# A change to a kernel

A Trainium2 kernel in raw Bass. Each change is traced through the code before it is run; then its result is given, and at the end why.

## The inputs

From the reference program:

~~~python
D_MODEL = 2048
BATCH = 1
SEQ = 128
DEPTH = 1
DEC_BATCH = 1
DEC_SEQ = 512
PAST_LEN = 128
GRID_W = 64
NA_HEADS = 8
NA_HEAD_DIM = 64
NA_WIDTH = NA_HEADS * NA_HEAD_DIM
NA_WIN_ROWS = 8
NA_WIN_COLS = 16
SG_GROUPS = 4
SG_GROUP_DIM = 128
SG_WIDTH = SG_GROUPS * SG_GROUP_DIM
SG_CHUNK = 128
RW_HEADS = 16
RW_HEAD_DIM = 64
RW_WIDTH = RW_HEADS * RW_HEAD_DIM
DECAY_LORA = 64
AAA_LORA = 64
GATE_LORA = 128
N_EXPERTS = 16
D_EXPERT = 1024
CAPACITY_FACTOR = 2
N_MOD = 6
NORM_EPS = 1e-6
GN_EPS = 64e-5
IN_COLS = 3 * NA_WIDTH + 2 * SG_WIDTH + 3 * RW_WIDTH + DECAY_LORA + AAA_LORA + GATE_LORA
kernel_name = 'hybrid_diffusion_natten_sgu_rwkv7_ec_step'
_drawn_inputs = setup_inputs
def setup_inputs(seed: int = 0) -> dict:
    key = jax.random.key(seed)
    ks = iter(jax.random.split(key, 40))
    L, D = DEPTH, D_MODEL
    def nrm(shape, scale):
        return scale * jax.random.normal(next(ks), shape, jnp.float32)
    return {
        'x_prompt': nrm((BATCH, SEQ, D), 1.0),
        'x_sample': nrm((DEC_BATCH, DEC_SEQ, D), 1.0),
        'cache_k': nrm((DEC_BATCH, L, PAST_LEN, NA_HEADS, NA_HEAD_DIM), 1.0),
        'cache_v': nrm((DEC_BATCH, L, PAST_LEN, NA_HEADS, NA_HEAD_DIM), 1.0),
        'state_wkv': nrm((DEC_BATCH, L, 2, RW_HEADS, RW_HEAD_DIM, RW_HEAD_DIM), 1.0),
        'c': nrm((DEC_BATCH, D), 1.0),
        'c_ctx': nrm((D,), 1.0),
        'w_ada': nrm((L, D, N_MOD * D), 0.5 * D ** -0.5),
        'b_ada': nrm((L, N_MOD * D), 0.02),
        'g_pre_mix': 1.0 + nrm((L, D), 0.02),
        'g_post_mix': 1.0 + nrm((L, D), 0.02),
        'g_pre_ffn': 1.0 + nrm((L, D), 0.02),
        'g_post_ffn': 1.0 + nrm((L, D), 0.02),
        'w_in': nrm((L, D, IN_COLS), D ** -0.5),
        'na_rpb': nrm((L, NA_HEADS, 2 * NA_WIN_ROWS - 1, 2 * NA_WIN_COLS - 1), 0.1),
        'sg_gain': 1.0 + nrm((L, SG_WIDTH), 0.02),
        'sg_w': nrm((L, SG_GROUPS, SG_CHUNK, SG_CHUNK), SG_CHUNK ** -0.5),
        'sg_b': 1.0 + nrm((L, SG_GROUPS, SG_CHUNK), 0.02),
        'rw_w0': jax.random.uniform(next(ks), (L, 2, RW_WIDTH), jnp.float32, -5.0, 0.0),
        'rw_w2': nrm((L, 2, DECAY_LORA, RW_WIDTH), 0.1 * DECAY_LORA ** -0.5),
        'rw_a0': nrm((L, 2, RW_WIDTH), 0.1),
        'rw_a2': nrm((L, 2, AAA_LORA, RW_WIDTH), 0.5 * AAA_LORA ** -0.5),
        'rw_g2': nrm((L, GATE_LORA, RW_WIDTH), GATE_LORA ** -0.5),
        'rw_kk': 0.85 + nrm((L, RW_WIDTH), 0.02),
        'rw_ka': 1.0 + nrm((L, RW_WIDTH), 0.02),
        'rw_rk': nrm((L, RW_HEADS, RW_HEAD_DIM), 0.1),
        'rw_ln_w': 1.0 + nrm((L, RW_WIDTH), 0.02),
        'rw_ln_b': nrm((L, RW_WIDTH), 0.02),
        'w_out': nrm((L, D, D), D ** -0.5),
        'w_router': nrm((L, D, N_EXPERTS), D ** -0.5),
        'w_gate': nrm((L, N_EXPERTS, D, D_EXPERT), D ** -0.5),
        'w_up': nrm((L, N_EXPERTS, D, D_EXPERT), D ** -0.5),
        'w_down': nrm((L, N_EXPERTS, D_EXPERT, D), D_EXPERT ** -0.5),
    }
def setup_inputs(seed=0):
    import zlib
    import numpy as np
    out = dict(_drawn_inputs(seed))
    spreads = {}
    factors = {'g_post_mix': 2.748,
     'g_post_ffn': 8.0,
     'na_rpb': 4.195,
     'sg_gain': 4.995,
     'sg_b': 3.567,
     'rw_w2': 6.546,
     'rw_kk': 3.505,
     'rw_ln_w': 4.347,
     'rw_ln_b': 8.0}
    for name, (base, spread) in spreads.items():
        noise = np.random.default_rng([zlib.crc32(name.encode()), seed]).standard_normal(out[name].shape)
        drawn = base * np.exp(spread * noise) if base else spread * noise
        out[name] = __import__('jax').numpy.asarray(drawn.astype(out[name].dtype))
    for name, factor in factors.items():
        out[name] = (out[name] * factor).astype(out[name].dtype)
    return out
~~~

## The kernel

This version passes the check below. Parts that the changes do not touch are left out, as marked.

~~~python
from contextlib import ExitStack
import itertools
import numpy as np
import concourse.bass as bass
from concourse import mybir
F32 = mybir.dt.float32
ALU = mybir.AluOpType
ACT = mybir.ActivationFunctionType
AX_X = mybir.AxisListType.X
P = 128
D = 2048
KD = D // P
TP, TS = 128, 512
T = TP + TS
NT = T // P
GRID_W, NAH, DH = 64, 8, 64
NAW = NAH * DH
SGG = 4
RW = 1024
NPAIR = RW // P
CK = 64
NCK = T // CK
NCP = TP // CK
NE, DE = 16, 1024
# ... lines 25 to 38 left out
    def link(self, ins):
        self.n += 1
        ins.then_inc(self.sem, 1)
        self.eng.wait_ge(self.sem, self.n)
# ... lines 43 to 46 left out
def block_modulation(nc, c, c_ctx, w_ada, b_ada, g_pre, vectors, rpb, x_prompt, x_sample, w_in, ident_d, par_d,
                     ident, cond_t, table, hT, gsc, shift, ring_in, w_got, spare):
    NB, TILES = 8, 4
# ... lines 50 to 52 left out
    NR_ALL = NV + 3 * KD
# ... lines 54 to 56 left out
    with ExitStack() as ctx:
        def sb(name, shape):
            return ctx.enter_context(nc.sbuf_tensor(name, shape, F32))
        def sem(name):
            return nc.alloc_semaphore(name)
# ... lines 62 to 66 left out
        vrow, par = sb("ada_vrow", [NR_ALL, P]), sb("ada_par", [P, NR_ALL])
# ... lines 68 to 99 left out
        def _(pool):
            nc.gpsimd.memset(table[:], NEG).then_inc(filled, 1)
            nc.gpsimd.memset(ident[:], 0.0).then_inc(ident_made, 1)
# ... lines 103 to 107 left out
            pool.dma_start(ident_d, ident[:]).then_inc(ident_out, 16)
# ... lines 109 to 113 left out
        def _(act):
# ... lines 115 to 123 left out
            act.dma_start(par_d, par[:, 0:NV]).then_inc(par_out, 16)
# ... lines 125 to 137 left out
        def _(pe):
            pe.wait_ge(silu_done, 1)
            pe.wait_ge(ident_made, 2)
            pe.transpose(turn[:, 0:2 * KD], cond_s[:], ident[0:2 * KD, 0:2 * KD]).then_inc(cond_turned, 1)
            pe.wait_ge(cond_ready, 2)
            pe.wait_ge(vec_in, 16 * (len(vectors) + 2))
            pe.transpose(turn[:, 2 * KD:2 * KD + NR_ALL], vrow[:], ident[0:NR_ALL, 0:NR_ALL]).then_inc(par_turned, 1)
# ... lines 145 to 168 left out
        def _(dve):
# ... lines 170 to 175 left out
            nc.vector.tensor_copy(par[:], turn[:, 2 * KD:2 * KD + NR_ALL]).then_inc(par_ready, 1)
# ... lines 177 to 203 left out
def recurrence_constants(nc, ch, consts, join):
    mask, half, kept, reset, halves = consts
# ... lines 206 to 240 left out
def block_projection(nc, w_in, w_ada, b_ada, cond, table, ident, hT, gsc, shift, ring, w_got, bias_d, mod_d, z_d, v_d,
# ... lines 242 to 249 left out
    NST = 3
    SPECIAL = {4: (v_d, 0), 5: (v_d, 1), 8: None, 9: None}
    SPEC = sorted(SPECIAL)
    GATES, KEYS, FIRST_AT = (8, 9), (14, 15, 16, 17), 21
# ... lines 254 to 262 left out
    SEQ_OF = {what: i for i, what in enumerate(SEQ)}
# ... lines 264 to 288 left out
    with ExitStack() as ctx:
        def sb(name, shape):
            return ctx.enter_context(nc.sbuf_tensor("pj_" + name, shape, F32))
        def sem(name):
            return nc.alloc_semaphore("pj_" + name)
# ... lines 294 to 301 left out
        gcol, par, blk, eps = sb("gcol", [P, SGG]), sb("par", [P, 72]), sb("blk", [P, P]), sb("eps", [P, 2])
# ... lines 303 to 313 left out
        mac, made, m_summed, m_added = (sem(n) for n in ("mac", "made", "msum", "madded"))
# ... lines 315 to 327 left out
        def _(sp):
# ... lines 329 to 343 left out
            sp.wait_ge(made, 2)
            for b in range(NBLK):
                if b == 6:
# ... lines 347 to 349 left out
                    sp.dma_start(par[:], par_d).then_inc(small_in, 16)
                if b in GATES_IN:
# ... lines 352 to 356 left out
                    sp.dma_start(ut[:], z_d[ZU + 2 * n:ZU + 2 * n + 2].rearrange("g p t -> p g t")).then_inc(ut_in, 16)
# ... lines 358 to 380 left out
        def _(pool):
            nc.gpsimd.memset(ones[:], 1.0).then_inc(made, 1)
            nc.gpsimd.memset(m_rows[:], 0.0).then_inc(made, 1)
# ... lines 384 to 404 left out
            for i, (b, kind) in enumerate(SEQ):
# ... lines 406 to 411 left out
                elif b not in SPECIAL:
                    pool.wait_ge(c11, b + 1)
                    pool.wait_ge(c12, b + 1)
                    pool.dma_start(z_d[ZROW[b]:ZROW[b] + 2].rearrange("g p t -> p g t"), stage[:, slot]).then_inc(out_sem[slot], 16)
# ... lines 416 to 433 left out
        def _(act):
            for k in range(0, KD, 2):
                nc.scalar.activation(hT[:, k, TP:T], hT[:, k, TP:T], ACT.Identity, scale=gsc[:, 1, k:k + 1], bias=shift[:, 1, k:k + 1])
                nc.scalar.activation(hT[:, k, 0:TP], hT[:, k, 0:TP], ACT.Identity, scale=gsc[:, 0, k:k + 1],
                                     bias=shift[:, 0, k:k + 1]).then_inc(h_act, 1)
# ... lines 439 to 450 left out
            def normalise_gates(b):
                n, flat = GATES.index(b), stage[:, SEQ_OF[(b, "rows")] % NST].rearrange("p a t -> p (a t)")
# ... lines 453 to 461 left out
            def normalise_keys(b):
# ... lines 463 to 467 left out
                for i in range(2):
                    nc.scalar.activation(side[:, i, :], stage[:, slot, i, :], ACT.Square, scale=par[:, 2 * n + i:2 * n + i + 1]).then_inc(key_squared, 1)
                for i in range(2):
                    act.wait_ge(key_summed, 2 * n + i + 1)
                    for h in range(2):
                        nc.scalar.activation(side[:, i, h * TH:(h + 1) * TH], bank(f"key{2 * i + h}", b)[:, 0:TH], ACT.Ln, bias=eps[:, 1:2]).then_inc(key_logged, 1)
                act.wait_ge(key_logged, 4 * n + 4)
                nc.scalar.activation(side[:], side[:], ACT.Exp, scale=-0.5).then_inc(key_rooted, 1)
            for b in range(NBLK):
# ... lines 477 to 479 left out
                if b - 1 in SPECIAL:
# ... lines 481 to 483 left out
                    flat = stage[:, i % NST].rearrange("p a t -> p (a t)")
# ... lines 485 to 602 left out
        def _(pe):
# ... lines 604 to 646 left out
            def mix(b):
                n, flat = GATES.index(b), stage[:, SEQ_OF[(b, "rows")] % NST].rearrange("p a t -> p (a t)")
# ... lines 649 to 665 left out
            def modulation_sums(g):
                free_bank("sum", g)
                pe.wait_ge(made, 2)
# ... lines 669 to 673 left out
            for b in range(NBLK):
# ... lines 675 to 700 left out
                    key_sums(b - 1, 1)
                product("p2", b, a_part(b, 0, 1), b_part(1, 0))
                if b == 0:
                    pe.wait_ge(t_ready, 4)
                product("p4", b, a_part(b, 1, 1), t4[:])
# ... lines 706 to 712 stand in the diff
    TILES = [1, 2, 3, 4, 0]
    PAIRS = [(p, t) for p in range(NP) for t in TILES]
    NPAIRS = len(PAIRS)
    HEADS = (slice(0, DH), slice(DH, P))
    BIASED = [(p, t, hh) for p, t in PAIRS for hh in range(2) if t]
    with ExitStack() as ctx:
        def sb(name, shape):
            return ctx.enter_context(nc.sbuf_tensor("at_" + name, shape, F32))
        def sem(name):
            return nc.alloc_semaphore("at_" + name)
        colmask, none = sb("colmask", [P, GRID_W]), sb("none", [P, TP])
        bias = sb("bias", [P, NB, T])
        pair_qk, vt, caches, _ = first_pair
        qt, ktile, ck, cv = pair_qk[:, 0:2], pair_qk[:, 2:4], caches[:, 0:2], caches[:, 2:4]
        kct, nk = sb("kct", [P, 2, P]), sb("nk", [P, 2, P])
        sc, pr, pt = sb("sc", [P, 2, T]), sb("pr", [P, 2, T]), sb("pt", [P, 2, T])
# ... lines 729 to 732 left out
        made, bias_ready, q_ready, pre_turned, kct_ready = (sem(n) for n in ("made", "biasrdy", "qready", "preturned", "kctr"))
        pair_in = (first_in, sem("pairin1"))
        bias_in = [sem(f"biasin{i}") for i in range(NB)]
        scored, maxed, negd, expd, turned_x, turned_y, cx, cy, pvd, rcd, scaled, ott, otc = (sem(n) for n in
            ("scored", "maxed", "negd", "expd", "turnedx", "turnedy", "cx", "cy", "pvd", "rcd", "scaled", "ott", "otc"))
        o_out, new_out = (sem("oout0"), sem("oout1")), (sem("newout0"), sem("newout1"))
        pch_sem = sem("pch")
        block = ctx.enter_context(nc.Block())
        toep = dram_ap(bias_d, GRID_W - 1, [[GRID_W * W2, NAH * NR], [W2 - 1, GRID_W], [1, GRID_W]])
# ... lines 742 to 747 left out
        def _(sp):
            def load_pair(p):
                s, cols = p % 2, slice(p * P, (p + 1) * P)
                if p >= 2:
                    sp.wait_ge(pvd, 5 * (p - 1))
                    sp.wait_ge(q_ready, p - 1)
                    sp.wait_ge(new_out[s], 32 * (p // 2))
                for dst, src in ((qt[:, s], z_d[ZQ + p]), (ktile[:, s], z_d[ZK + p]), (vt[:, s], v_d[:, :, cols].rearrange("t p c -> p t c")),
                                 (ck[:, s], cache_k[:, cols]), (cv[:, s], cache_v[:, cols])):
                    sp.dma_start(dst, src).then_inc(pair_in[s], 16)
            def load_bias(n):
# ... lines 759 to 761 left out
                for r2 in range(2):
                    row = (2 * p + hh) * NR + (GR - 1) - 2 * (t - 1) - r2
                    sp.dma_start(bias[r2 * GRID_W:(r2 + 1) * GRID_W, n % NB, 0:TS].rearrange("c (r k) -> c r k", k=GRID_W),
                                 toep[row:row + GR].rearrange("r c k -> c r k")).then_inc(bias_in[n % NB], 16)
            for p in range(NP):
                for n in range(8 * p, 8 * p + 8):
                    load_bias(n)
                    if n == 8 * p + (7 if p == 0 else 4) and p + 1 < NP:
                        if p == 0:
                            for stored in z_stored:
                                sp.wait_ge(*stored)
                        load_pair(p + 1)
                if p == NP - 2:
                    begin_sync(sp)
        @block.gpsimd
        def _(pool):
# ... lines 778 to 787 stand in the diff
                rows = slice(r2 * GRID_W, (r2 + 1) * GRID_W)
                m = colmask[rows, 0:GRID_W - NAW_C]
                pch.link(nc.gpsimd.affine_select(out=m, in_=m, compare_op=ALU.is_ge, fill=NEG, base=half,
                                                 pattern=[[1, GRID_W - NAW_C]], channel_multiplier=-1))
# ... lines 792 to 798 stand in the diff
                pool.dma_start(new_v[:, p * P:(p + 1) * P], vt[:, p % 2, 0, :]).then_inc(new_out[p % 2], 16)
            def store_o(p):
                pool.wait_ge(otc, 5 * (p + 1))
                pool.dma_start(o_d[p], ot[:, p % 2]).then_inc(o_out[p % 2], 16)
            for p in range(NP):
                for i in range(8):
                    n = 8 * p + i
                    pool.wait_ge(bias_in[n % NB], 32 * (n // NB + 1))
                    b3 = bias[:, n % NB, 0:TS].rearrange("p (r k) -> p r k", k=GRID_W)
# ... lines 808 to 812 left out
                    if i == 5 and p + 1 < NP:
                        scale_q(p + 1)
# ... lines 815 to 818 left out
        def _(pe):
# ... lines 820 to 825 left out
            def prepare(p):
                s = p % 2
                pe.wait_ge(pair_in[s], 80 * (p // 2 + 1))
                pe.transpose(X[:, 0:P], ck[:, s], ident[:])
                pe.transpose(X[:, P:2 * P], ktile[:, s, 0:TP], ident[:]).then_inc(pre_turned, 1)
            def scores(j):
# ... lines 832 to 834 left out
                pe.wait_ge(q_ready, p + 1)
# ... lines 836 to 843 left out
            def turn(v):
# ... lines 845 to 852 left out
                pe.transpose(Y[:, P:2 * P], pr[:, hh, 4 * P:5 * P], ident[:]).then_inc(turned_y, 1)
# ... lines 854 to 868 left out
            def turn_out(j):
                pe.wait_ge(scaled, j + 1)
                pe.transpose(ps_o[:, j % 2, P:2 * P], oq[:, j % 2].rearrange("p h d -> p (h d)"), ident[:]).then_inc(ott, 1)
# ... lines 872 to 892 left out
        def _(dve):
# ... lines 894 to 899 left out
            def maximum(v):
# ... lines 901 to 906 left out
                if t:
                    n = BIASED.index((p, t, hh))
                    dve.wait_ge(bias_ready, n + 1)
                    nc.vector.tensor_tensor_reduce(sc[:, hh, :], ps_s[:, hh, 0:T], bias[:, n % NB, :], 1.0, NEG, ALU.add, ALU.max, top).then_inc(maxed, 1)
                else:
                    nc.vector.tensor_tensor_reduce(sc[:, hh, TS:T], ps_s[:, hh, TS:T], none[:], 1.0, NEG, ALU.add, ALU.max, top).then_inc(maxed, 1)
# ... lines 913 to 919 left out
            def scale(j):
                dve.wait_ge(expd, 2 * j + 2)
                nc.vector.reciprocal(rc[:, j % 2, :], sm[:, j % 2, :]).then_inc(rcd, 1)
                dve.wait_ge(rcd, j + 1)
                dve.wait_ge(pvd, j + 1)
                if j >= 2:
# ... lines 926 to 933 stand in the diff
                take_turned(2 * j)
                if j + 1 < NPAIRS:
                    maximum(2 * j + 2)
                take_turned(2 * j + 1)
                if j + 1 < NPAIRS:
                    maximum(2 * j + 3)
# ... lines 940 to 945 stand in the diff
                j, hh = v // 2, v % 2
                c0 = 0 if PAIRS[j][1] else TS
                act.wait_ge(negd, v + 1)
                if v >= 2:
                    act.wait_ge(turned_y, v - 1)
                if j >= 2:
                    act.wait_ge(rcd, j - 1)
                nc.scalar.activation(pr[:, hh, c0:T], sc[:, hh, c0:T], ACT.Exp, bias=nmx[:, j % 2, hh:hh + 1],
# ... lines 954 to 957 left out
                    act.wait_ge(turned_x, long_units(v + 1))
                    nc.scalar.copy(pt[:, hh, 0:3 * P], ps_t[:, 0, 0:3 * P]).then_inc(cx, 1)
            def take_out(j):
                p, t = PAIRS[j]
                act.wait_ge(ott, j + 1)
# ... lines 963 to 968 stand in the diff
                take_turned(2 * j)
                take_turned(2 * j + 1)
                if j + 1 < NPAIRS:
                    exponent(2 * j + 2)
                if j:
# ... lines 974 to 977 left out
            begin_scalar(act)
    return [(o_out[i], 16 * (NP // 2)) for i in range(2)]
def rwkv_programs(nc, outer, z_d, kk_d, par_d, w2, a2, state, ident_d, o_raw_d, state_out, ffn_d, lb_d, tb_d, consts, first_pair, stage, rows_out):
# ... lines 981 to 983 left out
    NS, NQ = 4, 5
    HB, BC = CK // 2, NCK // 2
    SB = 8
    FIRST_LV, LAST_LV = 2, 4
    LEVELS = range(FIRST_LV, LAST_LV + 1)
# ... lines 989 to 993 left out
    def front_jobs(v):
        return [("w", 0, v), ("w", 1, v), ("a", 0, v), ("a", 1, v), ("s0", 0, v)] if v < NU else []
    def plan(u):
        w0, w1, a0, a1, s0 = front_jobs(u + 1) or [None] * 5
        now = u < NU
        sc = [("sc", b, u) if now else None for b in range(NCK // 2)]
# ... lines 1000 to 1003 left out
        items = [w0, a0, w1, a1, s0, "slot", "scan", sc[0], "slot", sc[1], "slot", sc[2], turn0, "slot", sc[3], turn1, "slot", lv["x", 0, 2], sc[4], "slot", lv["x", 1, 2], "slot", "removal",
# ... lines 1005 to 1042 left out
    def sb(name, shape):
        return outer.enter_context(nc.sbuf_tensor("rw_" + name, shape, F32))
    def sem(name):
        return nc.alloc_semaphore("rw_" + name)
    eye, par, pp = sb("eye", [P, DH]), sb("par", [P, 72]), sb("pp", [P, 10])
    mask, half, kept, reset, halves = consts
    xwa = sb("xwa", [P, T])
    wa2, sin = sb("wa2", [P, 2, 2, P]), sb("sin", [P, 2, 2, DH])
    rt, kt, vt, kk = sb("rt", [P, T]), sb("kt", [P, T]), sb("vt", [P, T]), sb("kk", [P, T])
# ... lines 1052 to 1059 left out
    s0, fo = pair_c[:, 0:2].rearrange("p c (h k) -> p (c h) k", k=DH), pair_c[:, 2:4].rearrange("p c (h k) -> p (c h) k", k=DH)
    moved = sem("moved")
    once_in, loads, loads_w = sem("once"), sem("loads"), [sem("loadsw" + str(k)) for k in range(2)]
    job, act_ev, dve_ev = sem("job"), sem("actev"), sem("dveev")
    par_ready = sem("parrdy")
    cs_done, pq_done, bk_done, ex_done, ec_done, halved, rb_done, bkp_done, pad_done = (sem(n) for n in
# ... lines 1066 to 1079 left out
    def sync_steps(sp):
        def load(p):
            for dst, row in ((kt, ZKC), (rt, ZR), (vt, ZV)):
                sp.dma_start(dst[:], z_d[bass.ds(row + p, 1)].rearrange("o p t -> p (o t)")).then_inc(loads, 16)
            sp.dma_start(kk[:], kk_d[bass.ds(p, 1)].rearrange("o p t -> p (o t)")).then_inc(loads, 16)
# ... lines 1085 to 1090 left out
    def gpsimd_steps(pool):
# ... lines 1092 to 1094 left out
        def front(v):
# ... lines 1096 to 1099 left out
            nc.gpsimd.tensor_tensor(hc[:], c3(cs[:])[:, :, CK - 1], halves[:], ALU.mult).then_inc(pq_done, 1)
            pool.wait_ge(pq_done, 3 * v + 1)
            nc.gpsimd.tensor_tensor(c3(pq[:]), c3(cs[:]), hc[:].unsqueeze(2).to_broadcast([P, NCK, CK]), ALU.subtract).then_inc(pq_done, 1)
            pool.wait_ge(pq_done, 3 * v + 2)
            nc.gpsimd.tensor_tensor(qq[:], pq[:], sg[:], ALU.subtract).then_inc(pq_done, 1)
# ... lines 1105 to 1122 left out
    def tensor_steps(pe):
# ... lines 1124 to 1132 left out
        def front_job(key, bank):
# ... lines 1134 to 1137 left out
            if kind == "s0":
# ... lines 1139 to 1145 left out
    def scalar_steps(act):
        def front_empty(key, bank):
# ... lines 1148 to 1150 left out
            if kind == "w":
                if b == 0:
                    if u:
                        act.wait_ge(pq_done, 3 * u)
# ... lines 1155 to 1157 left out
                a = nc.scalar.activation(sg[:, cols], bank[:, 0:HALF], ACT.Tanh, scale=0.5, bias=pp[:, 5 + u % 2:6 + u % 2])
            elif kind == "a":
                a = nc.scalar.activation(ar[:, cols], bank[:, 0:HALF], ACT.Tanh, scale=0.5, bias=pp[:, 7 + u % 2:8 + u % 2])
            else:
                a = nc.scalar.copy(s0[:, u % 4, :], bank[:, 0:DH])
            a.then_inc(act_ev, 1)
# ... lines 1164 to 1170 stand in the diff
                dst, src, scale = e_in, (qq if v % 2 else pq), s
# ... lines 1172 to 1177 stand in the diff
            nc.scalar.activation(ec[:, v % NQ, :], hc[:], ACT.Exp, scale=-LAM).then_inc(ec_done, 1)
            act.wait_ge(ec_done, 2 * v + 1)
            act.wait_ge(act_ev, RANK[G["s0", 0, v]])
            c = ORDER[v % 2][NCP]
            nc.scalar.activation(s0e[:, v % NQ, :], s0[:, v % 4, :], ACT.Copy, scale=ec[:, v % NQ, c:c + 1]).then_inc(ec_done, 1)
        return front_empty, exponential, chunk_decays
    def vector_steps(dve):
        p9 = par[:].rearrange("p (v k) -> p v k", k=NPAIR)
        def scan(v):
            dve.wait_ge(shifted, v + 1)
            nc.vector.tensor_tensor_scan(cs[:], reset[:], sg[:], 0.0, ALU.mult, ALU.add).then_inc(cs_done, 1)
        def removal(v):
            dve.wait_ge(act_ev, RANK[G["a", 1, v]])
            dve.wait_ge(loads, (v // 2 + 1) * NLOAD)
            nc.vector.scalar_tensor_tensor(bb[:], ar[:], 1.0, kk[:], ALU.add, ALU.mult).then_inc(cs_done, 1)
        def scaled(which, v):
            dve.wait_ge(ex_done, 3 * v + 2)
            dve.wait_ge(bk_done, 2 * v + 2)
            dve.wait_ge(cs_done, 2 * v + 2)
            nc.vector.scalar_tensor_tensor(bk[:, v % 2, which * NCK:(which + 1) * NCK, :], c3((bb, kd)[which][:]), (0.5, 1.0)[which], c3(e_inv[:]),
                                           ALU.mult, ALU.mult).then_inc(bkp_done, 1)
        def scaled_a(v):
            dve.wait_ge(ex_done, 3 * v + 3)
            nc.vector.scalar_tensor_tensor(aq[:, v % NQ, :, 0, :], c3(kk[:]), -1.0, c3(e_ex[:]), ALU.mult, ALU.mult).then_inc(pad_done, 1)
        def vectors(p):
            nc.vector.tensor_scalar(pp[:, 0:9], p9[:, :, bass.ds(p, 1)].rearrange("p v o -> p (v o)"), 0.5, None, ALU.mult).then_inc(par_ready, 1)
            dve.wait_ge(par_ready, 2 * p + 1)
            nc.vector.tensor_scalar(pp[:, 9:10], pp[:, 1:2], -1.0, 1.0, ALU.mult, ALU.add).then_inc(par_ready, 1)
        def first_front():
            dve.wait_ge(act_ev, RANK[G["w", 1, 0]])
            nc.vector.tensor_scalar(sg[:], sg[:], 1.0, 1.0, ALU.add, ALU.mult).then_inc(shifted, 1)
            scan(0)
            dve.wait_ge(cs_done, 1)
            nc.vector.tensor_tensor(hc[:], c3(cs[:])[:, :, CK - 1], halves[:], ALU.mult).then_inc(pq_done, 1)
            dve.wait_ge(pq_done, 1)
            nc.vector.tensor_tensor(c3(pq[:]), c3(cs[:]), hc[:].unsqueeze(2).to_broadcast([P, NCK, CK]), ALU.subtract).then_inc(pq_done, 1)
            dve.wait_ge(pq_done, 2)
            nc.vector.tensor_tensor(qq[:], pq[:], sg[:], ALU.subtract).then_inc(pq_done, 1)
        return scan, removal, scaled, scaled_a, vectors, first_front
    def begin_sync(sp):
        load, load_w = sync_steps(sp)
        for rows in HEADS:
            sp.dma_start(eye[rows, :], ident_d[rows, rows]).then_inc(once_in, 16)
        sp.dma_start(par[:], par_d).then_inc(once_in, 16)
        sp.dma_start(xwa[:], z_d[ZX]).then_inc(once_in, 16)
        load_w(0)
        load(0)
        load_w(1)
# ... lines 1226 to 1231 stand in the diff
            return ctx.enter_context(nc.sbuf_tensor("rw_" + name, shape, F32))
        bktok = sb("bktok", [P, NS, 2 * NCK, DH])
        vtok = sb("vtok", [P, 3, NCK, DH])
        sc = sb("sc", [P, NS, NCK, 2, 2 * CK])
        blk, prod, comp = sb("blk", [2 * SB, 81 * SB]), sb("prod", [2 * SB, 12 * NCK]), sb("comp", [P, NCK, SB])
# ... lines 1237 to 1243 left out
        zero = rows_out[:].rearrange("p a t -> p (a t)")[:, 0:D // 2]
# ... lines 1245 to 1249 left out
        def _(sp):
# ... lines 1251 to 1258 left out
            def blocks_out(u):
                sp.wait_ge(dve_ev, RANK[G["sc", NCK // 2 - 1, u]])
                sp.wait_ge(moved, ZEROS + MOVED * u)
                for h in range(2):
                    sp.dma_start(lb_d[h, 0:CK * NCK * CK].rearrange("(s c t) -> s c t", s=CK, t=CK), sc[HEADS[h], u % NS, :, 0, 0:CK]).then_inc(moved, 16)
# ... lines 1264 to 1275 left out
            for u in range(NU):
                q = u // 2
                if u % 2 and q + 1 < NPAIR:
# ... lines 1279 to 1281 left out
                    sp.wait_ge(act_ev, max(RANK[G["s0", 0, u]], RANK[G["vt", 1, u - 1]]))
# ... lines 1283 to 1294 left out
        def _(pool):
# ... lines 1296 to 1300 left out
            for s in (*o_ev, *u_ev, osum_done, o_out, fo_out):
                pool.sem_inc(s, 1)
# ... lines 1303 to 1358 left out
        def _(pe):
            emptied, heads, front_job = tensor_steps(pe)
            def run_job(key):
# ... lines 1362 to 1365 left out
                if kind == "x":
                    lv = key[2]
                    pe.wait_ge(turned, 6 * u + 2 * (lv - FIRST_LV) + b + 1)
# ... lines 1369 to 1400 left out
            def stage(v, i, s):
# ... lines 1402 to 1407 left out
                if s == "pw":
                    if i == 0:
                        emptied([("bk", 2, v), ("vt", 1, v - v % 2), ("sc", NCK // 2 - 1, v)])
# ... lines 1411 to 1419 left out
                    heads(ov, vk, sc[:, n, c, 1, CK:2 * CK], i + 1 == NCK, False, skip_group_check=True)
                    mm = heads(wv, sc[:, n, c, 1, 0:CK], vk, True, i == 0)
# ... lines 1422 to 1431 left out
                    heads(uv, tw[:, n, c, :], wsb[:, k, :], True, True).then_inc(u_done[k], 1)
                else:
                    pe.wait_ge(u_ev[k], q + 2)
                    if i + 1 < NCK:
                        heads(zv, bktok[:, n, c, :], usb[:, k, :], False, True, skip_group_check=True)
                    heads(ov, usb[:, k, :], sc[:, n, c, 0, CK:2 * CK], False, True, skip_group_check=True).then_inc(z_done[k], 1)
# ... lines 1438 to 1444 stand in the diff
                run_job(key)
            for u, line in enumerate(LINES):
                if u == NU + 2:
                    emptied(JOBS[-R:])
                for item in line:
                    if item[0] == "seq":
# ... lines 1451 to 1453 left out
                    elif not isinstance(item, str):
                        spare_products(zo[:, 0], fillings.get(item, 0))
                        run_job(item)
        @block.scalar
        def _(act):
            front_empty, exponential, chunk_decays = scalar_steps(act)
            def empty(key):
                kind, b, u = key[0], key[1], key[-1]
                bank = rot[:, G[key] % R]
                if kind in ("w", "a", "s0"):
# ... lines 1464 to 1472 left out
            def halve(u, dst, c0, c1, other):
                act.wait_ge(dve_ev, RANK[G["sc", (c1 - 1) // 2, u]])
                if u:
                    act.wait_ge(job, G["x", 1, LAST_LV if other else LAST_LV - 1, u - 1] + 1)
                for h in range(2):
                    lt = sc[:, u % NS, c0:c1, 0, HB * h:HB * h + HB]
                    a = nc.scalar.activation(dst[:, c0:c1, HB * h:HB * h + HB], lt, ACT.Copy, scale=half[:, (h + other) % 2:(h + other) % 2 + 1])
# ... lines 1480 to 1528 left out
        def _(dve):
            scan, removal, scaled, scaled_a, vectors, first_front = vector_steps(dve)
            def turn(u, b):
                nc.vector.transpose(chunks(tm, b).rearrange("p c k -> p (c k)"), chunks(tt, b).rearrange("p c k -> p (c k)")).then_inc(turned, 1)
            def empty(key):
# ... lines 1534 to 1537 left out
                if kind == "sc":
                    nc.vector.tensor_tensor(sc[:, u % NS, 2 * b:2 * b + 2].rearrange("p c i n -> p (c i) n"), bank.rearrange("p (i n) -> p i n", n=2 * CK),
                                            mask[:, d:d + 1, :].to_broadcast([P, 4, 2 * CK]), ALU.mult).then_inc(dve_ev, 1)
# ... lines 1541 to 1555 left out
            def stage(v, i, s):
# ... lines 1557 to 1564 left out
                    dve.wait_ge(spread, decays_made(v))
                dve.wait_ge(z_done[k], q + 1)
                z, old = zo[:, k, 0:DH], ste[:, k, :]
                if i == NCP - 1:
                    nc.vector.scalar_tensor_tensor(fs[:, k, :], z, ec[:, r, c:c + 1], old, ALU.mult, ALU.add).then_inc(s_ready[k], 1)
                elif i == 0:
# ... lines 1571 to 1578 stand in the diff
            scaled(1, 0)
            scaled_a(0)
            for u, line in enumerate(LINES):
                if u % 2 and u + 1 < NU:
                    dve.wait_ge(bk_done, 2 * u + 2)
                    vectors(u // 2 + 1)
                for item in line:
# ... lines 1586 to 1591 left out
                    elif item == "scan":
                        scan(u + 1)
                    elif item == "removal":
                        removal(u + 1)
                    elif item in ("pad_b", "pad_k"):
                        scaled(("pad_b", "pad_k").index(item), u + 1)
                    elif item == "pad_a":
# ... lines 1599 to 1605 stand in the diff
    sp.dma_start(ring[:, slot, :], w_out[0, k * P:(k + 1) * P, :]).then_inc(ring_in[slot], 16)
def rwkv_output_programs(nc, ctx, z_d, o_raw_d, par_d, g2, o_d, mod_d, gains, cst_d, w_all, arena, ps, gr, mr):
    PARTS = (2, 4, 5)
    H, NB, FIRST, LAG = T // 2, 3, 5, 6
    def sb(name, shape):
        return ctx.enter_context(nc.sbuf_tensor("ro_" + name, shape, F32))
    def sem(name):
        return nc.alloc_semaphore("ro_" + name)
    def rows(place, first, n, width):
        flat = place.rearrange("p s d -> p (s d)")
        return flat[:, first:first + n * width].rearrange("p (n t) -> p n t", n=n)
    par, mean_w, eps = sb("par", [P, 72]), sb("mean_w", [P, P]), sb("eps", [P, 1])
# ... lines 1618 to 1628 left out
    par_in, sx_in, g2_in, made, sx_done = sem("parin"), sem("sxin"), sem("g2in"), sem("made"), sem("sx")
    o_in, rk_in, v_in = ([sem(f"{n}{p}") for p in range(NPAIR)] for n in ("oin", "rkin", "vin"))
    meaned, centred, squared, vard, rsd, rk_done, bonused, weighed, scaled, gated, done, out = (sem(n) for n in
        ("meaned", "centred", "squared", "vard", "rsd", "rk", "bonused", "weighed", "scaled", "gated", "done", "out"))
# ... lines 1633 to 1639 left out
    def sync_load(sp, p):
# ... lines 1641 to 1643 left out
        sp.dma_start(rt[:, p % NB, :], z_d[ZR + p]).then_inc(rk_in[p], 16)
        sp.dma_start(kt[:, p % NB, :], z_d[ZKC + p]).then_inc(rk_in[p], 16)
        sp.dma_start(vt(p), z_d[ZV + p]).then_inc(v_in[p], 16)
    def sync_constants(sp, i):
        if i == 0:
            sp.dma_start(par[:], par_d).then_inc(par_in, 16)
        elif i == 1:
            sp.dma_start(sx, z_d[ZX + 1]).then_inc(sx_in, 16)
        elif i == 2:
            sp.dma_start(g2s, g2[0]).then_inc(g2_in, 16)
    def gpsimd(pool):
# ... lines 1655 to 1657 left out
        def scale(q):
            pool.wait_ge(rsd, q + 1)
            pool.wait_ge(squared, q + 1)
            nc.gpsimd.tensor_tensor(o[:, q, :], o[:, q, :], rs[:, q, :], ALU.mult).then_inc(scaled, 1)
        def store(q):
            pool.wait_ge(done, q + 1)
            pool.dma_start(o_d[8 + q], o[:, q, :]).then_inc(out, 16)
# ... lines 1665 to 1692 left out
    def tensor_mean(pe, p):
        if p == 0:
            pe.wait_ge(made, 1)
# ... lines 1696 to 1699 left out
    def tensor_bonus(pe, p):
        pe.wait_ge(rk_done, p + 1)
        if p == 0:
            pe.wait_ge(made, 2)
# ... lines 1704 to 1722 left out
    def scalar(act):
# ... lines 1724 to 1726 left out
        def logarithm(q):
            act.wait_ge(vard, q + 1)
            nc.scalar.activation(two(rs[:, q, :]), even, ACT.Ln, bias=eps[:]).then_inc(logd, 1)
        def root(q):
            act.wait_ge(logd, q + 1)
            nc.scalar.activation(rs[:, q, :], rs[:, q, :], ACT.Exp, scale=-0.5).then_inc(rsd, 1)
        act.wait_ge(made, 1)
# ... lines 1734 to 1748 left out
    def vector(dve):
# ... lines 1750 to 1758 left out
        def finish_pair(q):
            dve.wait_ge(scaled, q + 1)
# ... lines 1761 to 1763 left out
            nc.vector.scalar_tensor_tensor(two(o[:, q, :]), two(o[:, q, :]), par[:, 32 + q:33 + q], gate_place(q), ALU.add, ALU.mult).then_inc(done, 1)
# ... lines 1765 to 1769 left out
        last.then_inc(made, 1)
        dve.wait_ge(made, 1)
# ... lines 1772 to 1774 left out
        last.then_inc(made, 1)
# ... lines 1776 to 1799 left out
def block_output_and_experts(nc, z_d, o_raw_d, par_d, g2, gains, o_d, w_out, w_all, res_in, ring_in, mod_d, cst_d, x_prompt, x_sample, w_router,
# ... lines 1801 to 1816 left out
    with ExitStack() as ctx:
        def sb(name, shape, dt=F32):
            return ctx.enter_context(nc.sbuf_tensor("oe_" + name, shape, dt))
        def sem(name):
            return nc.alloc_semaphore("oe_" + name)
        consts, ot = arena[:, 0:3], arena[:, 3:5].rearrange("p s (k t) -> p s k t", k=KD)
# ... lines 1823 to 1827 left out
        ident, wr, eps = sb("ident", [P, P]), sb("wr", [P, KD, NE]), sb("eps", [P, 1])
# ... lines 1829 to 1842 left out
        once, made, o_in, o1_in, w_used, bank_done = sem("once"), sem("made"), sem("oin"), sem("o1in"), sem("wused"), sem("bankdone")
# ... lines 1844 to 1874 left out
        def _(sp):
            def load_o(t):
                sp.wait_ge(w_used, (t - 1) * SLABS)
                sp.dma_start(ot[:, t % 2], o_d[:, :, ORDER[t] * P:(ORDER[t] + 1) * P].rearrange("k p t -> p k t")).then_inc(o_in, 16)
# ... lines 1879 to 1889 left out
            sp.dma_start(ot[:, 0, 0:HALF_K], o_d[0:HALF_K, :, ORDER[0] * P:(ORDER[0] + 1) * P].rearrange("k p t -> p k t")).then_inc(o_in, 16)
# ... lines 1891 to 1899 left out
            sp.dma_start(ident[:], ident_d).then_inc(once, 16)
            sp.dma_start(wr[:], w_router[0].rearrange("(k p) e -> p k e", p=P)).then_inc(once, 16)
            load_x(0)
            for n in range(RING, NT * SLABS):
# ... lines 1904 to 1911 left out
                if n == RING + 5:
                    sp.wait_ge(ro_bonused, NPAIR)
                    for i in range(2):
                        sp.dma_start(consts[:, i, :], const_rows(i, 1)).then_inc(rows_in[i], 16)
                if n == SLABS + 3:
                    sp.wait_ge(ro_done, NPAIR)
                    sp.dma_start(consts[:, 2, :], const_rows(2, 1)).then_inc(rows_in[2], 16)
# ... lines 1919 to 1946 left out
        def _(pool):
# ... lines 1948 to 1950 left out
            pool.dma_start(ot[:, 1], o_d[:, :, ORDER[1] * P:(ORDER[1] + 1) * P].rearrange("k p t -> p k t")).then_inc(o1_in, 16)
            for t in range(NT):
# ... lines 1953 to 1956 left out
                if t == NT - 2:
                    for i in range(3):
                        pool.dma_start(consts[:, i, :], const_rows(i, 0)).then_inc(rows_in_0[i], 16)
# ... lines 1960 to 1992 left out
        def _(pe):
# ... lines 1994 to 2007 left out
            def turn_back(t):
                pe.wait_ge(lt_made, t + 1)
                pe.transpose(ps[:, banks(t) + 1, 0:NE], lt[:], ident[0:NE, 0:NE]).then_inc(back, 1)
            def flip(t):
                pe.wait_ge(affd, t + 1)
                pe.transpose(ps[0:NE, banks(t) + 2, 0:P], af[:, t, :], ident[:]).then_inc(atd, 1)
            def sample_rows():
                pe.wait_ge(found, 1)
                pe.transpose(ps[0:CAPS, 7, 0:NE], row[:, 0:CAPS], ident[0:NE, 0:NE])
                pe.transpose(ps[:, 7, NE:2 * NE], twice_s[:], ident[0:NE, 0:NE]).then_inc(rows_turned, 1)
            def prompt_rows():
# ... lines 2019 to 2021 left out
                pe.transpose(ps[0:64, 3, 2 * NE:3 * NE], twice_p[:], ident[0:NE, 0:NE]).then_inc(rows_turned, 1)
# ... lines 2023 to 2108 left out
            for t in range(NT):
# ... lines 2110 to 2137 left out
                for h in range(4):
# ... lines 2139 to 2145 left out
                    if t == 0 and h == 0:
                        pe.wait_ge(once, 16 * 6)
                        pe.transpose(ps[:, 7, 0:4 * KD], crow[:], ident[0:4 * KD, 0:4 * KD]).then_inc(cturned, 1)
# ... lines 2149 to 2154 left out
            for step in range(2 * EARLY):
                j, kk = step // 2, step % 2
# ... lines 2157 to 2182 left out
        def _(act):
            ro_scalar(act)
            act.wait_ge(made, 1)
            nc.scalar.activation(dummy[:, 0:1], eps[:], ACT.Sqrt)
            def squares(t):
# ... lines 2188 to 2194 left out
                nc.scalar.activation(st[:, t, 5:6], st[:, t, 4:5], ACT.Sqrt, scale=1.0 / D, bias=eps[:]).then_inc(root1, 1)
# ... lines 2196 to 2199 left out
            for t in range(NT):
# ... lines 2201 to 2207 left out
                nc.scalar.activation(st[:, t, 10:11], st[:, t, 9:10], ACT.Sqrt, scale=1.0 / D, bias=eps[:]).then_inc(root2, 1)
# ... lines 2209 to 2214 left out
                nc.scalar.activation(af[:, t, :], lg[:], ACT.Exp, bias=afs[:, t, 1:2], accum_out=afs[:, t, 2:3]).then_inc(expd, 1)
# ... lines 2216 to 2254 left out
        def _(dve):
            link = Chain(dve, sem("dch")).link
            nc.vector.memset(eps[:], NORM_EPS).then_inc(made, 1)
# ... lines 2258 to 2266 left out
            dve.sem_inc(cmade, 1)
# ... lines 2268 to 2336 left out
            nc.vector.tensor_scalar(row[:, CAPS:M], at[:, CAPS:M], float(TS), None, ALU.add).then_inc(found, 1)
# ... lines 2338 to 2402 left out
def final_programs(nc, ctx, ffn_d, ring, arena, x1_in, g2_in, eps, ident, ps, y_act, y_dve, y_prompt, y_sample):
# ... lines 2404 to 2406 left out
    def sb(name, shape):
        return ctx.enter_context(nc.sbuf_tensor("fi_" + name, shape, F32))
    def sem(name):
        return nc.alloc_semaphore("fi_" + name)
# ... lines 2411 to 2413 left out
    ss, multiplied, scaled, summed, copied, done, out, chain = (sem(n) for n in ("ss", "multiplied", "scaled", "summed", "copied", "done", "out", "ch"))
# ... lines 2415 to 2440 left out
    def tensor(pe):
# ... lines 2442 to 2448 left out
        for i, t in enumerate(ON_PE):
            pe.wait_ge(scaled, i + 1)
# ... lines 2451 to 2454 left out
    def scalar(act):
        for i, t in enumerate(ARRIVE):
# ... lines 2457 to 2459 left out
            nc.scalar.activation(st[:, t, 1:2], st[:, t, 0:1], ACT.Sqrt, scale=1.0 / D, bias=eps[:]).then_inc(ss, 1)
# ... lines 2461 to 2464 left out
    def vector(dve):
        link = Chain(dve, chain).link
# ... lines 2467 to 2480 left out
        for t in ON_PE:
            inverse(t)
            nc.vector.scalar_tensor_tensor(fg[:, t, :], f[:, t, :], st[:, t, 2:3], g2[min(t, 1)], ALU.mult, ALU.mult).then_inc(scaled, 1)
# ... lines 2484 to 2492 left out
def trunk_mixers(nc, a, s):
# ... lines 2494 to 2497 left out
    vectors = [(channel_rows(a[n]), NPAIR * (2 if n in ("rw_w0", "rw_a0") else 1))
               for n in ("rw_kk", "rw_ka", "rw_rk", "rw_ln_w", "rw_ln_b", "rw_w0", "rw_a0")]
    with ExitStack() as outer:
        consts = tuple(outer.enter_context(nc.sbuf_tensor("mixers_" + n, shape, F32)) for n, shape in
                       (("mask", [P, 2, 2 * CK]), ("half", [P, 2]), ("kept", [P, 7, 2, CK // 2]), ("reset", [P, T]), ("halves", [P, NCK])))
        ident = outer.enter_context(nc.sbuf_tensor("mixers_ident", [P, P], F32))
        pair_qk = outer.enter_context(nc.sbuf_tensor("mixers_pair_qk", [P, 4, T], F32))
        pair_q, pair_k = pair_qk[:, 0:2], pair_qk[:, 2:4]
        pair_v = outer.enter_context(nc.sbuf_tensor("mixers_pair_v", [P, 2, NT, P], F32))
        pair_c = outer.enter_context(nc.sbuf_tensor("mixers_pair_c", [P, 4, P], F32))
        first_in = nc.alloc_semaphore("mixers_pair_in")
        flat = "a b c h d -> (a b c) (h d)"
        cache_k, cache_v = a["cache_k"].rearrange(flat), a["cache_v"].rearrange(flat)
        def load_first(sp, done):
            for dst, src in ((pair_q[:, 0], s["z"][ZQ]), (pair_k[:, 0], s["z"][ZK]), (pair_v[:, 0], s["v"][:, :, 0:P].rearrange("t p c -> p t c")),
                             (pair_c[:, 0], cache_k[:, 0:P]), (pair_c[:, 2], cache_v[:, 0:P])):
                sp.dma_start(dst, src).then_inc(done, 16)
        stage = outer.enter_context(nc.sbuf_tensor("mixers_stage", [P, 3, 2, T], F32))
        first_pair = (pair_qk, pair_v, pair_c, load_first)
        with ExitStack() as ctx:
            def sb(name, shape):
                return ctx.enter_context(nc.sbuf_tensor("head_" + name, shape, F32))
            cond_t, table = sb("cond_t", [P, 2, KD]), sb("table", [NAH * NR, W2])
            hT, gsc, shift, ring_in = sb("hT", [P, KD, T]), sb("gsc", [P, 2, KD]), sb("shift", [P, 2, KD]), sb("ring_in", [P, 2, KD, 256])
            w_got = [nc.alloc_semaphore(f"head_w_in{i}") for i in range(2)]
            block_modulation(nc, a["c"], a["c_ctx"], a["w_ada"], a["b_ada"], a["g_pre_mix"], vectors, a["na_rpb"], a["x_prompt"], a["x_sample"],
                             a["w_in"], s["ident"], s["par"], ident, cond_t, table, hT, gsc, shift, ring_in, w_got, stage)
            z_stored = block_projection(nc, a["w_in"], a["w_ada"], a["b_ada"], cond_t[:].rearrange("p c k -> p (c k)"), table, ident, hT, gsc, shift, ring_in, w_got,
                             s["bias"], s["mod"], s["z"], s["v"], a["sg_gain"], a["sg_w"], a["sg_b"], s["par"], s["kk"], s["o"], consts,
# ... lines 2527 to 2536 stand in the diff
    gains = (a["g_post_mix"], a["g_pre_ffn"], a["g_post_ffn"])
    with ExitStack() as ctx:
        ring = ctx.enter_context(nc.sbuf_tensor("experts_ring", [P, 12, D], F32))
        slot_in = [nc.alloc_semaphore(f"experts_slot{i}") for i in range(12)]
        res_in, ring_in = [nc.alloc_semaphore(f"w_out_res_in{i}") for i in range(3)], [nc.alloc_semaphore(f"w_out_ring_in{i}") for i in range(6)]
        arena = ctx.enter_context(nc.sbuf_tensor("tail_arena", [P, 10, D], F32))
        x1_in, g2_in = [nc.alloc_semaphore(f"final_x1_in{t}") for t in range(NT)], nc.alloc_semaphore("final_g2_in")
        block_output_and_experts(nc, s["z"], s["o_raw"], s["par"], a["rw_g2"], gains, s["o"], a["w_out"], ring, res_in, ring_in, s["mod"], s["cst"], a["x_prompt"], a["x_sample"],
                                 a["w_router"], s["ident"], s["x1"], s["h2"], weights, slot_in, s["ffn"], arena, x1_in, g2_in, a["y_prompt"], a["y_sample"])
_INS = ["x_prompt", "x_sample", "cache_k", "cache_v", "state_wkv", "c", "c_ctx", "w_ada", "b_ada", "g_pre_mix", "g_post_mix",
        "g_pre_ffn", "g_post_ffn", "w_in", "na_rpb", "sg_gain", "sg_w", "sg_b", "rw_w0", "rw_w2", "rw_a0", "rw_a2", "rw_g2",
        "rw_kk", "rw_ka", "rw_rk", "rw_ln_w", "rw_ln_b", "w_out", "w_router", "w_gate", "w_up", "w_down"]
_OUTS = [("y_prompt", (1, TP, D)), ("y_sample", (1, TS, D)), ("new_cache_k", (1, 1, TP, NAH, DH)),
         ("new_cache_v", (1, 1, TP, NAH, DH)), ("new_state_wkv", (1, 1, 2, 16, DH, DH))]
_SCRATCH = [("mod", (2, 6 * D)), ("ident", (P, P)), ("z", (NZ, P, T)), ("v", (NT, P, NAW)),
            ("bias", (NAH * 15, GRID_W * (2 * GRID_W - 1))), ("par", (P, 72)), ("kk", (NPAIR, P, T)), ("cst", (2, 3, D)), ("o", (KD, P, T)),
# ... lines 2553 to 2568 left out
~~~

## The check

Each version is built for the chip and then run in the instruction-level simulator with its race detector on. The run must end, and the outputs must be finite and agree with the reference within bounds. A version can fail by a data race, a semaphore race, a deadlock, NaN or inf, wrong values, a read of memory that it has not written, or a refusal by the build. The simulator fills memory that was never written with NaN and refuses most reads of bytes that still belong to an earlier tile. The race detector takes semaphore waits and drains, with what follows from them, as order. Queue order serves between TensorE's matmuls and transposes, except in the row-tile case below; on another engine it does not order a compute instruction's write after an earlier compute instruction's read, whatever the distance. It also counts as data races, when nothing orders them, two engines on one PSUM bank and 32-partition quadrant, reads included; two matmuls from different row tiles of one tiling mode into one bank and quadrant; and two Pool instructions in which different Q7 cores both read or both write the same 16 partitions, the cores being counted from each operand's start partition. A wait on an engine's compute instruction covers its earlier compute instructions. Most reads of SBUF or PSUM bytes last written under another tensor's name are refused, padding included.

## Change 1, to the kernel above

~~~diff
--- before.py
+++ after.py
@@ -706,7 +706,7 @@
                 summed(b, 4)
                 product("p3", b, s4[:, s], b_part(1, 1))
     return [(out_sem[i], 16 * sum(stored(j) for j in range(i, len(SEQ), NST))) for i in range(NST)]
-def block_attention(nc, z_d, v_d, cache_k, cache_v, ident, bias_d, o_d, new_k, new_v, first_pair, first_in, z_stored, begin_sync, begin_scalar, ot, mask):
+def block_attention(nc, z_d, v_d, cache_k, cache_v, ident, bias_d, o_d, new_k, new_v, first_pair, first_in, z_stored, begin_sync, begin_scalar, begin_vector, ot, mask):
     GR = TS // GRID_W
     QS = DH ** -0.5
     NP, NB = NAH // 2, 8
@@ -778,10 +778,7 @@
             def scale_q(p):
                 pool.wait_ge(pair_in[p % 2], 80 * (p // 2 + 1))
                 nc.gpsimd.tensor_scalar(qt[:, p % 2], qt[:, p % 2], QS, None, ALU.mult).then_inc(q_ready, 1)
-            scale_q(0)
             pch = Chain(pool, pch_sem)
-            nc.gpsimd.memset(none[:], 0.0)
-            pch.link(nc.gpsimd.memset(bias[:, :, TS:], 0.0))
             pch.link(nc.gpsimd.memset(colmask[:], 0.0))
             half = NAW_C // 2
             for r2 in range(2):
@@ -792,7 +789,6 @@
                 m = colmask[rows, NAW_C:GRID_W]
                 pch.link(nc.gpsimd.affine_select(out=m, in_=m, compare_op=ALU.is_ge, fill=NEG, base=half - 1 - NAW_C,
                                                  pattern=[[-1, GRID_W - NAW_C]], channel_multiplier=1))
-            pool.sem_inc(made, 1)
             def store_new(p):
                 pool.wait_ge(kct_ready, p + 1)
                 pool.dma_start(new_k[:, p * P:(p + 1) * P], nk[:, p % 2]).then_inc(new_out[p % 2], 16)
@@ -926,8 +922,10 @@
                     dve.wait_ge(ott, j - 1)
                 nc.vector.tensor_tensor(oq[:, j % 2], ps_o[:, j % 2, 0:P].rearrange("p (h d) -> p h d", d=DH),
                                         rc[:, j % 2, :].unsqueeze(2).to_broadcast([P, 2, DH]), ALU.mult).then_inc(scaled, 1)
-            dve.wait_ge(made, 1)
+            nc.vector.memset(none[:], 0.0).then_inc(made, 1)
+            nc.vector.memset(bias[:, :, TS:], 0.0).then_inc(made, 1)
             keys(0)
+            dve.wait_ge(made, 2)
             maximum(0)
             maximum(1)
             for j in range(NPAIRS):
@@ -940,6 +938,7 @@
                 if j % 5 == 3 and j + 2 < NPAIRS:
                     keys(j // 5 + 1)
                 scale(j)
+            begin_vector(dve)
         @block.scalar
         def _(act):
             def exponent(v):
@@ -963,6 +962,8 @@
                 if p >= 2 and t == TILES[0]:
                     act.wait_ge(o_out[p % 2], 16 * (p // 2))
                 nc.scalar.copy(ot[:, p % 2, t * P:(t + 1) * P], ps_o[:, j % 2, P:2 * P]).then_inc(otc, 1)
+            act.wait_ge(pair_in[0], 80)
+            nc.scalar.activation(qt[:, 0], qt[:, 0], ACT.Copy, scale=QS).then_inc(q_ready, 1)
             exponent(0)
             exponent(1)
             for j in range(NPAIRS):
@@ -1164,7 +1165,7 @@
         def exponential(which, v):
             s = LAM if v % 2 else -LAM
             if which == "exp_in":
-                act.wait_ge(pq_done, 3 * v + 3)
+                act.wait_ge(pq_done, 3 * v + 2 + v % 2)
                 if v:
                     act.wait_ge(pad_done, v)
                     act.wait_ge(rb_done, v)
@@ -1172,6 +1173,7 @@
             elif which == "exp_inv":
                 dst, src, scale = e_inv, (qq if v % 2 else pq), -s
             else:
+                act.wait_ge(pq_done, 3 * v + 3)
                 dst, src, scale = e_ex, (pq if v % 2 else qq), s
             nc.scalar.activation(dst[:], src[:], ACT.Exp, scale=scale).then_inc(ex_done, 1)
         def chunk_decays(v):
@@ -1226,6 +1228,10 @@
     def begin_scalar(act):
         act.wait_ge(once_in, 4 * 16)
         nc.scalar.activation(xwa[0:64, :], xwa[0:64, :], ACT.Tanh).then_inc(act_ev, 1)
+    def begin_vector(dve):
+        scan, removal, scaled, scaled_a, vectors, first_front = vector_steps(dve)
+        dve.wait_ge(once_in, 4 * 16)
+        vectors(0)
     def main(pending):
       with ExitStack() as ctx:
         def sb(name, shape):
@@ -1438,7 +1444,7 @@
             def spare_products(bank, n, cols=2 * P):
                 for _ in range(n):
                     pe.matmul(bank[:, 0:cols], mask[:, 0, :], mask[:].rearrange("p d n -> p (d n)")[:, 0:cols], start=True, stop=True)
-            fillings = {("s0", 0, 1): 5, ("sc", 0, 0): 6, ("x", 0, FIRST_LV, 0): 8}
+            fillings = {("s0", 0, 1): 9, ("x", 0, FIRST_LV, 0): 8}
             pe.wait_ge(once_in, 4 * 16)
             pe.wait_ge(act_ev, 1)
             for key in front_jobs(0):
@@ -1571,8 +1577,6 @@
                     nc.vector.tensor_tensor(st[:, k, :], z, ecp[:, r, c:c + 1].to_broadcast([P, DH]), ALU.mult).then_inc(s_ready[k], 1)
                 else:
                     nc.vector.scalar_tensor_tensor(st[:, k, :], z, ecp[:, r, c:c + 1], old, ALU.mult, ALU.add).then_inc(s_ready[k], 1)
-            dve.wait_ge(once_in, 4 * 16)
-            vectors(0)
             first_front()
             removal(0)
             scaled(0, 0)
@@ -1599,7 +1603,7 @@
                         scaled_a(u + 1)
                     elif not isinstance(item, str) and not on_act(item):
                         empty(item)
-    return begin_sync, begin_scalar, main
+    return begin_sync, begin_scalar, begin_vector, main
 def load_w_out(sp, w_out, ring, ring_in, n, res):
     slabs, slot = KD - res, n % len(ring_in)
     k = res + n % slabs
@@ -2527,10 +2531,10 @@
                                         first_pair, first_in, stage)
         rows_out = outer.enter_context(nc.sbuf_tensor("mixers_rows_out", [P, 2, T], F32))
         states = "a b d h v k -> (a b d) h v k"
-        begin_sync, begin_scalar, recurrence = rwkv_programs(nc, outer, s["z"], s["kk"], s["par"], a["rw_w2"], a["rw_a2"], a["state_wkv"].rearrange(states), s["ident"],
+        begin_sync, begin_scalar, begin_vector, recurrence = rwkv_programs(nc, outer, s["z"], s["kk"], s["par"], a["rw_w2"], a["rw_a2"], a["state_wkv"].rearrange(states), s["ident"],
                                                       s["o_raw"], a["new_state_wkv"].rearrange(states), s["ffn"], s["lb"], s["tb"], consts, first_pair, stage, rows_out)
         pending = block_attention(nc, s["z"], s["v"], cache_k, cache_v, ident, s["bias"], s["o"], a["new_cache_k"].rearrange(flat),
-                                  a["new_cache_v"].rearrange(flat), first_pair, first_in, z_stored, begin_sync, begin_scalar, rows_out, consts[0])
+                                  a["new_cache_v"].rearrange(flat), first_pair, first_in, z_stored, begin_sync, begin_scalar, begin_vector, rows_out, consts[0])
         recurrence(pending)
 def trunk_experts(nc, a, s):
     weights = (a["w_gate"], a["w_up"], a["w_down"])
~~~

### Trace

1. The diff, hunk by hunk.
 - The signature of `block_attention` gains `begin_vector`.
 - Pool loses `scale_q(0)`, the memsets of `none` and `bias[:, :, TS:]`, and `pool.sem_inc(made, 1)`.
 - DVE gains the two memsets, each incrementing `made`. Its wait becomes `dve.wait_ge(made, 2)`, placed after `keys(0)`.
 - DVE calls `begin_vector(dve)` at its end.
 - ACT gains a wait on `pair_in[0]` and a scaled Copy of `qt[:, 0]` that increments `q_ready`.
 - `exponential` waits on `pq_done` for 3v+2+(v%2), and `e_ex` waits for 3v+3.
 - `vectors(0)` with its `once_in` wait moves from `main` into `begin_vector`.
 - `fillings` changes from 5, 6, 8 to 9, 8.
 - The returns and call sites carry the new name.

2. The moved memsets. `none` is written by DVE and read by DVE in `maximum` for t = 0. `bias[:, n % NB, TS:T]` is read by DVE as part of `bias[:, n % NB, :]`. Pool and the SP loads use columns `0:TS` only, so columns 512 to 639 are disjoint from them. `made` reaches 2 by two DVE instructions and `dve.wait_ge(made, 2)` precedes `maximum(0)`. That wait closes the read after write on the same engine, which the Trainium skill says queue order would not. Both are fp32 SBUF memsets, legal on VectorE. In the printed lines the only wait on this block's `made` is that one.

3. The Pool chain. `pch` now starts with the memset of `colmask`. `link` increments and waits for n = 1, 2 and so on, and the affine selects follow it. The count lives in the Chain object, so removing one link shifts nothing else in print.

4. The new ACT instruction. `qt[:, 0]` is `pair_qk[:, 0]`, [128, 640] fp32 in SBUF. Its bytes come from `load_first` or an equivalent five DMAs on `first_in`, 5 × 16 = 80, and `act.wait_ge(pair_in[0], 80)` covers them. A Copy with an immediate scale is legal and in place. The value is q times 0.125, the same as before. The later overwrite is `load_pair(2)`, after `pvd` 5 and `q_ready` 1.

5. Who increments `q_ready` now? Previously every increment came from Pool in program order: scale_q(0), scale_q(1), scale_q(2), scale_q(3). Now number one is meant to come from ACT and the other three from Pool. The waits are `pe.wait_ge(q_ready, p + 1)` in `scores` and `sp.wait_ge(q_ready, p - 1)` in `load_pair`. Is Pool's first increment ordered after ACT's?
 - Pool at p = 0: i runs 0 to 5, each waiting `bias_in[n % NB]` for 32. At i = 5, `scale_q(1)` waits `pair_in[1]` for 80 and increments `q_ready`.
 - SP at p = 0: `load_bias(0)` to `load_bias(7)`, all first uses of the eight slots. After n = 7 it waits for the `z_stored` semaphores, which belong to the projection's output DMAs, and then `load_pair(1)`. With p = 1 the branch `if p >= 2` is skipped, so there is no wait on `q_ready` or `pvd`.
 - ACT waits only for `pair_in[0]`, then copies.
 No edge in this chain runs from the ACT copy to Pool's `scale_q(1)`.

6. Can a left-out line supply that edge? Lines 808 to 812 of Pool's loop are not printed. If `store_new(0)` sits there it waits `kct_ready` 1, which follows from `keys(0)` and `pre_turned`. PE's `prepare(0)` raises `pre_turned` after `pair_in[0]` 80 and the two transposes, without waiting for `q_ready`. `keys(0)` on DVE stands before `maximum(0)` and needs no scores. So that path does not pass through the ACT copy either. `store_o(0)` needs `otc` 5, which does pass through ACT, but it stores the finished pair 0; whether it sits before i = 5 of p = 0 is not printed. That would put the scaling of pair 1 behind all of pair 0's outputs, and those need biases of n = 6 and 7, which Pool prepares only after i = 5, so it could not stand there.

7. What follows at PE. `scores(0)` waits `q_ready` for 1. If ACT is late, Pool's increment for pair 1 makes the value 1, and PE reads `qt[:, 0]` while ACT has not written it. In the usual timing ACT's increment arrives first, since `load_pair(1)` comes behind sixteen bias DMAs. The values then come out right, but the wait for 1 can be met by either increment. The same holds for `sp.wait_ge(q_ready, 1)` in `load_pair(2)`. The waits for 2 need both increments, since Pool's third comes only after `pair_in[0]` reaches 160, behind `load_pair(2)`.

8. `exponential`. For v = 0, `exp_in` reads `pq`, written by the increment numbered 3v+2 = 2, and the wait is 2. For v = 1 it reads `qq`, written at 3v+3 = 6, and the wait is 3+2+1 = 6. `exp_inv` reads the same source as `exp_in`. `exp_ex` reads `qq` for even v, behind its own wait for 3v+3. `hc` in `chunk_decays` is written at 3v+1, already covered. For the last v the same arithmetic holds. Before `pq` is overwritten, Pool's wait is in left-out lines, unaffected by reads that only start earlier.

9. `begin_vector`. `once_in` gets four DMAs from `begin_sync` (two `eye`, `par`, `xwa`), 64 in all, issued by SP after p = NP − 2. SP's remaining waits depend on DVE units that precede `begin_vector` on its queue, so no cycle forms. `pp` and `par` live in `outer`. `vectors(0)` raises `par_ready` to 1 and 2 as before, and `vectors(1)` later expects 2p+1 = 3. `vector_steps` only defines functions in its printed lines.

10. `fillings`. Nine products into `zo[:, 0]` at key ("s0", 0, 1), none at ("sc", 0, 0). They are TensorE writes with start=True, four more at a place that had five. They read only `mask`. The bank is the same one the earlier fillers used at that key.

11. Weighing. The memsets, the exponential waits, the early `vectors(0)` and the fillers close. `q_ready` does not: ACT and Pool increment it with no order between the first two increments, and waits for 1 depend on which arrives. The associated read of `qt[:, 0]` would be a data race only if that wrong increment were the one taken, so the semaphore fault is the one expected to be met first. The forecast is a semaphore race on `q_ready`.

Verdict before the run: it fails with a semaphore race (chance of passing: 14 in 100).

### Result

The version failed with a semaphore race.

~~~text
SemaphoreRace: Pool (I-4392) increments semaphore 219:at_qready from 1 to 2 and is not ordered after PE (I-4475)'s wait for it >= 1, which can be met by Activation (I-5671) (incremented it to 1) and also by this update: on hardware the wait may pass after either.
~~~

## Trying a fix

Steps 5 to 7 found it. at_qready is `q_ready`: Activation I-5671 is the new Copy of `qt[:, 0]`, Pool I-4392 is `scale_q(1)`, and PE I-4475 waits for 1 in `scores`. Pool must increment after Activation; a wait inside `scale_q` supplies that order.

~~~diff
--- before.py
+++ after.py
@@ -778,4 +778,5 @@
             def scale_q(p):
                 pool.wait_ge(pair_in[p % 2], 80 * (p // 2 + 1))
+                pool.wait_ge(q_ready, p)
                 nc.gpsimd.tensor_scalar(qt[:, p % 2], qt[:, p % 2], QS, None, ALU.mult).then_inc(q_ready, 1)
             pch = Chain(pool, pch_sem)
~~~

Before `scale_q(1)` only Activation can raise `q_ready`, so Pool's increment to 2 follows the one that PE and SP count. For p = 2 and 3 the wait names a count already due. Activation's Copy needs only `pair_in[0]` at 80, so no cycle forms. The remaining risk is a second fault hidden by the first, in the early `vectors(0)`, the memsets or the `pq_done` waits; their printed counts agree, so passing is likely. Chance of passing: 86 in 100.

The patched version passed the check.

The pass confirms that Pool's wait closes the reported fault, and the patched version was not run on a chip. It cures the fault; it gives up only the freedom of `scale_q(1)`, and of what follows it on Pool's queue, to run before ACT's Copy, and no part of the change. No run tested the waits for p = 2 and 3 alone. An order after PE's wait would also serve, and it too would put Pool's increment after Activation's.

## Why change 1 failed

An increment that a wait did not count is safe when it is ordered after that wait, or after the increments that the wait counted. The message reports the missing order after the wait; the trace shows that the other is missing too. Before the change `scale_q(0)` stood first on Pool, so every increment of `q_ready` came from one engine, in sequence.

A chip could be harmed: with ACT late, Pool's increment would release PE onto `qt[:, 0]` unscaled or in the middle of the write, since the Trainium skill ("Trainium Architecture — The Big Picture") makes engines order only through semaphores. The sixteen bias DMAs ahead of `load_pair(1)` make that unlikely (not run).

The trace in hindsight. The trace's forecast was right. Step 5 decided it, by finding that Pool's path to `scale_q(1)` never passes through ACT's copy; step 7 named PE's wait for 1, the one in the message.

Step 7 has two slips. It says "The same holds for `sp.wait_ge(q_ready, 1)` in `load_pair(2)`", but `sp.wait_ge(pvd, 5 * (p - 1))` stands before that wait, and pair 0's `pvd` counts need ACT's exponentials, which follow the copy on ACT's queue; ACT's increment has therefore already arrived there. The other is "Pool's third comes only after `pair_in[0]` reaches 160". Pool's increments are now `scale_q(1)`, `scale_q(2)` and `scale_q(3)`; the one behind `pair_in[0]` at 160 is `scale_q(2)`, Pool's second. Its conclusion about waits for 2 stands.

Step 6 argued around the left-out lines of Pool's loop, and the message settles that no edge hid there. The conditional data race of step 11 is absent from the patched version. That version's pass also supports the closings of steps 2, 8, 9 and 10 under this check.

To carry over. When one increment of a counting semaphore moves to another engine, look for an edge that orders it, directly or through the wait itself, before the next engine's increment; without one, a wait for the first count can be met by the wrong producer.
